# A change to a kernel

A Trainium2 kernel in raw Bass. Each change is traced through the code before it is run; then its result is given, and at the end why.

## The inputs

From the reference program:

~~~python
D_MODEL = 2048
BATCH = 1
SEQ = 256
DEPTH = 2
MIX_WIDTH = D_MODEL
SWA_WIDTH = MIX_WIDTH // 2
DN_WIDTH = MIX_WIDTH - SWA_WIDTH
HEAD_DIM = 64
N_Q_HEADS = SWA_WIDTH // HEAD_DIM
KV_GROUP = 8
N_KV_HEADS = N_Q_HEADS // KV_GROUP
WINDOW = 128
BLOCK = 128
ROPE_THETA = 10000.0
DN_HEAD_DIM = 128
DN_HEADS = DN_WIDTH // DN_HEAD_DIM
CONV_WIDTH = 4
CHUNK = 64
N_EXPERTS = 16
N_GROUPS = 4
EXPERTS_PER_GROUP = N_EXPERTS // N_GROUPS
TOP_K = 2
D_EXPERT = D_MODEL // 4
ALPHA = (2 * DEPTH) ** 0.25
BETA_INIT = (8 * DEPTH) ** -0.25
LN_EPS = 1e-5
RMS_EPS = 1e-6
SWA_KV_DIM = N_KV_HEADS * HEAD_DIM
DN_QKV_DIM = 3 * DN_WIDTH
PROJ_SIZES = (SWA_WIDTH, SWA_KV_DIM, SWA_KV_DIM, DN_QKV_DIM, DN_WIDTH, DN_HEADS, DN_HEADS)
PROJ_DIM = sum(PROJ_SIZES)
kernel_name = "hymba_swa_sink_gdn_grouped_moe_deepnorm"
_drawn_inputs = setup_inputs
def setup_inputs(seed: int = 0) -> dict:
    key = jax.random.key(seed)
    ks = jax.random.split(key, 20)
    f32 = jnp.float32
    def nrm(k, shape, scale):
        return jax.random.normal(k, shape, f32) * scale
    x = nrm(ks[0], (BATCH, SEQ, D_MODEL), 1.0)
    positions = jnp.broadcast_to(jnp.arange(SEQ, dtype=jnp.int32), (BATCH, SEQ))
    w_in = nrm(ks[1], (DEPTH, D_MODEL, PROJ_DIM), D_MODEL ** -0.5)
    attn_sinks = nrm(ks[2], (DEPTH, N_Q_HEADS), 0.5)
    conv_w = nrm(ks[3], (DEPTH, CONV_WIDTH, DN_QKV_DIM), CONV_WIDTH ** -0.5)
    a_log = jnp.log(jax.random.uniform(ks[4], (DEPTH, DN_HEADS), f32, 1.0, 16.0))
    dt = jnp.exp(jax.random.uniform(ks[5], (DEPTH, DN_HEADS), f32, math.log(1e-3), math.log(1e-1)))
    dt_bias = dt + jnp.log(-jnp.expm1(-dt))
    dn_norm_w = 1.0 + nrm(ks[6], (DEPTH, DN_HEAD_DIM), 0.02)
    w_out = nrm(ks[7], (DEPTH, MIX_WIDTH, D_MODEL), MIX_WIDTH ** -0.5 * BETA_INIT)
    ln1_g = 1.0 + nrm(ks[8], (DEPTH, D_MODEL), 0.02)
    ln1_b = nrm(ks[9], (DEPTH, D_MODEL), 0.02)
    router_w = nrm(ks[10], (D_MODEL, N_EXPERTS), D_MODEL ** -0.5)
    router_bias = nrm(ks[11], (N_EXPERTS,), 0.01)
    w_gate = nrm(ks[12], (DEPTH, N_EXPERTS, D_MODEL, D_EXPERT), D_MODEL ** -0.5)
    w_up = nrm(ks[13], (DEPTH, N_EXPERTS, D_MODEL, D_EXPERT), D_MODEL ** -0.5)
    w_down = nrm(ks[14], (DEPTH, N_EXPERTS, D_EXPERT, D_MODEL), D_EXPERT ** -0.5 * BETA_INIT)
    ln2_g = 1.0 + nrm(ks[15], (DEPTH, D_MODEL), 0.02)
    ln2_b = nrm(ks[16], (DEPTH, D_MODEL), 0.02)
    return {"x": x, "positions": positions, "w_in": w_in, "attn_sinks": attn_sinks,
            "conv_w": conv_w, "a_log": a_log, "dt_bias": dt_bias, "dn_norm_w": dn_norm_w,
            "w_out": w_out, "ln1_g": ln1_g, "ln1_b": ln1_b, "router_w": router_w,
            "router_bias": router_bias, "w_gate": w_gate, "w_up": w_up, "w_down": w_down,
            "ln2_g": ln2_g, "ln2_b": ln2_b}
def setup_inputs(seed=0):
    import zlib
    import numpy as np
    out = dict(_drawn_inputs(seed))
    spreads = {}
    factors = {'attn_sinks': 4.108, 'dn_norm_w': 3.969}
    for name, (base, spread) in spreads.items():
        noise = np.random.default_rng([zlib.crc32(name.encode()), seed]).standard_normal(out[name].shape)
        drawn = base * np.exp(spread * noise) if base else spread * noise
        out[name] = jnp.asarray(drawn.astype(out[name].dtype))
    for name, factor in factors.items():
        out[name] = (out[name] * factor).astype(out[name].dtype)
    return out
~~~

## The kernel

This version passes the check below. Parts that the changes do not touch are left out, as marked.

~~~python
import math
from contextlib import ExitStack
import numpy as np
import concourse.bass as bass
from concourse import mybir
F32 = mybir.dt.float32
F32R = mybir.dt.float32r
I32 = mybir.dt.int32
ACT = mybir.ActivationFunctionType
ALU = mybir.AluOpType
AX = mybir.AxisListType
P = 128
# ... lines 13 to 21 left out
class Signal:
    def __init__(self, sem, per):
        self.sem, self.per = sem, per
    def at(self, turn, n):
        return turn * self.per + n
class Steps:
    def __init__(self, eng, counted, turn):
        self.eng, self.counted, self.turn, self.n = eng, counted, turn, 0
# ... lines 30 to 32 left out
    def sync(self):
        self.eng.wait_ge(self.counted.sem, self.counted.at(self.turn, self.n))
# ... lines 35 to 37 left out
    def close(self):
        if self.counted.per != self.n:
            raise ValueError(f"{self.counted.sem.name} takes {self.n} steps a turn, not {self.counted.per}")
# ... lines 41 to 45 left out
def trunk(nc, x_in, positions, w_in, attn_sinks, conv_w, a_log, dt_bias, dn_norm_w, w_out, ln1_g, ln1_b,
# ... lines 47 to 58 left out
    n_exp = router_w.shape[1]
    F = w_gate.shape[3]
    FC = F // P
    EPG = n_exp // N_GROUPS
    EXTRA = 2 * T // SLOTS
    TURNS = n_exp + EXTRA
    assert n_exp % 2 == 0 and EXTRA % 2 == 0
    ALPHA = float((2 * depth) ** 0.25)
    HALF = n_dn // 2
    PANEL = 512
    PIECE = 4 * PANEL
    assert (T, NT, KC, HALF * P, FC) == (2 * P, 2, 16, PANEL, 4) and n_kv == 2 and dk == P
    off_kv = q_dim
    off_dn = q_dim + 2 * kv_dim
    off_z = off_dn + 3 * dn_dim
    off_ab = off_z + dn_dim
    assert 2 * n_dn == 16 and n_exp == 16
    IN_PANELS = [("kv", off_kv), ("q", 0), ("q", PANEL)]
    IN_PANELS += [("dn", off_dn + which * dn_dim + half * PANEL) for half in range(2) for which in range(3)]
    IN_PANELS += [("z", off_z), ("z", off_z + PANEL)]
    N_IN = len(IN_PANELS)
    N_OUT = D // PANEL
    MIX_PIECES = 4 * (N_IN - 1 + N_OUT)
    FAST = [1, 2, 3, 4, 5, 6, 7, 8, 9, 10, 13]
    N_FAST = len(FAST)
    HW = PANEL // 2
    PLAIN = [i for i in range(N_IN + N_OUT) if i not in FAST]
    ORDER = [(i, j) for i in range(1, N_IN) for j in range(4)]
    ORDER += [(i, j) for i in (N_IN, N_IN + 1) for j in range(2)]
    ORDER += [(i, j) for j in (2, 3) for i in (N_IN, N_IN + 1)]
    ORDER += [(i, j) for i in (N_IN + 2, N_IN + 3) for j in range(4)]
    assert len(ORDER) == MIX_PIECES
    SCATTER_BANKS = [4, 5, 6, 7, 1, 3, 4, 1]
    GATHER_BANKS = [0, 1, 3, 0]
    DOWN_ORDER = [1, 2, 3, 0]
    PART_BANKS = [4, 7]
    POOL_FINAL = [(0, 1024, 1536), (0, 1536, 2048), (1, 1792, 2048)]
    DVE_FINAL = [(0, 0, 512), (0, 512, 1024), (1, 0, 512), (1, 512, 1024), (1, 1024, 1536), (1, 1536, 1792)]
    NORM_BANKS = [4, 6, 7, 5]
    XT_BANKS = [[0, 1, 2, 3, 4, 5, 6, 7], [0, 1, 6, 7, 2, 3, 0, 1]]
    PAIR_OF_BANKS = {0: (0, 4), 11: (2, 3), 12: (0, 1), 14: (2, 3)}
    FAST_BANKS = {1: (1, 2, 3, 6), 13: (2, 3, 0, 1)}
    FAST_BANKS.update({i: (0, 1, 2, 3) for i in range(2, 11)})
    PRODUCTS = [("P1", 0, 0), ("P2", 1, 0), ("P6", 1, 1), ("P5", 2, 0), ("P7", 2, 1), ("P4", 3, 1), ("P3", 3, 0)]
    FIRST_IN_BANK = ("P1", "P2", "P5", "P4")
    TURNED = list(range(3, 9))
    SWAPPED = ("P5", "P7", "P4", "P3")
    EXP_SLOTS = 12
    PAIR_PIECES = 24
    EXTRA_SLOTS, FIRST = 4, 5
# ... lines 109 to 116 stand in the diff
    lead_last = {home: g for g, home in LEAD_HOME.items()}
    for g in range(LEAD + FIRST, LEAD_PIECES):
        late = g >= LEAD_PIECES - EXP_SLOTS
        usable = [home for home in range(LEAD + FIRST) if 3 * late <= home < LEAD or (LEAD <= home < LEAD + 2 and g < PAIR_PIECES + 16 and lead_last[home] < PAIR_PIECES)]
        LEAD_HOME[g] = min(usable, key=lambda home: lead_last[home])
        lead_last[LEAD_HOME[g]] = g
    LEAD_USES = [sum(home == s for home in LEAD_HOME.values()) for s in range(LEAD + FIRST)]
    assert all(uses <= 2 * LEAD_PAIRS for uses in LEAD_USES)
    PAIR_COUNTED = PAIR_PIECES - 2
    assert MIX_PIECES % RING == 0 and PAIR_PIECES == 2 * EXP_SLOTS
    MIX_USES = MIX_PIECES // RING
    GATHER_TURNS = ((0, 1), (2,), (3,), ())
    LEVELS = P.bit_length() - 1
    N_FLAGS = 3 * n_exp
    AB_AT, TAPS_AT, COLS_AT = T, T + 64, T + 64 + 12 * n_dn
    assert COLS_AT + 2 * depth * KC <= PANEL
    ctx = ExitStack()
    with ctx:
        def sb(name, shape, dt=F32):
            return ctx.enter_context(nc.sbuf_tensor(name, shape, dt))
        def signal(name, per):
            return Signal(ctx.enter_context(nc.semaphore(name)), per)
        ring = sb("ring", [P, RING + 2, PIECE])
        x_nat = sb("x_nat", [P, NT, D])
        x_t = sb("x_t", [P, KC * T])
        xT = x_t[:, :].rearrange("p (c t) -> p c t", c=KC)
        spare = ring[:, RING:RING + 2, :].rearrange("p r n -> p (r n)")
        def combined(m, which):
            at = (m % 2) * 6 * HW + which * 2 * HW
            return spare[:, at:at + 2 * HW].rearrange("p (a n) -> p a n", a=2)
        mix_acc = sb("mix_acc", [P, KC * T])
        mixT = mix_acc[:, :].rearrange("p (c t) -> p c t", c=KC)
        acc = mix_acc[:, :].rearrange("p (t d) -> p t d", t=NT)
        region_a = sb("region_a", [P, 7168])
        region_a_at = nc.sbuf_base - 4 * 7168
        probs = region_a[:, 0:6144].rearrange("p (h k) -> p h k", h=n_q)
        def dn_mat(i):
            return region_a[:, i * 1024:(i + 1) * 1024].rearrange("p (t h c) -> p t h c", t=NT, h=HALF)
        decay, l_t, a_t = (dn_mat(i) for i in range(3))
        inv_t = dn_mat(4)
        BLK = P // 2
        blocks = [slice(0, BLK), slice(BLK, P)]
        def dn_blocks(at):
            return region_a[:, at:at + 512].rearrange("p (t h c) -> p t h c", t=NT, h=HALF)
        inv_c, invt_c, masked = dn_blocks(3072), dn_blocks(3584), dn_blocks(5120)
        act_n = region_a[:, 0:PANEL]
        hid_n = region_a[:, PANEL:2 * PANEL]
        hid_t = region_a[:, 2 * PANEL:3 * PANEL].rearrange("p (f s) -> p f s", f=FC)
# ... lines 165 to 169 left out
        assert 1792 + 2 * D + NT * P <= 6144
        region_bq = sb("region_b", [P, 4 * PIECE])
        region_b, conv_sq = region_bq[:, 0:3 * PIECE], region_bq[:, 3 * PIECE:]
        kv_w = region_b[:, PIECE:PIECE + KC * 2 * kv_dim].rearrange("p (k n) -> p k n", k=KC)
        assert PIECE + KC * 2 * kv_dim <= 6144
# ... lines 175 to 243 left out
        before = sb("before", [P, EPG, EPG])
# ... lines 245 to 263 left out
        w_fold = w_rout[:, :, n_exp:2 * n_exp]
        ln1_cols = sb("ln1_cols", [P, 2, depth, KC])
        fold_parts = sb("fold_parts", [P, 2, n_exp])
        beta_w = sb("beta_w", [P, n_exp])
        sinks = sb("sinks", [P, n_q])
        a_log_b = sb("a_log_b", [P, n_dn])
        dt_b = sb("dt_b", [P, n_dn])
        dn_w = small(P)
        taps_nat = small(P, rows=4 * 3 * n_dn)
        taps = small(4 * 3 * n_dn)
        mx = small(NT, n_q)
        sink_e = small(NT, n_q)
        row_sum = small(NT, n_q)
        gates = small(10, NT, n_dn)
        g_nat = small(NT, n_dn)
        beta = small(NT, n_dn)
        gc = small(3, n_dn)
        gfac = small(4, n_dn)
        gate_rows = small(2, 64)
        gate_rows_t = small(P)
        rms = small(4, HALF)
        stats = sb("stats", [P, NT, D // PANEL, 6])
        mean_var = sb("mean_var", [P, NT, 2])
        ln2_cols = sb("ln2_cols", [P, 2, depth, KC])
        ln2_rows = region_b[0:2 * depth * KC, 0:P]
        ln_s = sb("ln_s", [P, 3, NT])
        r = sb("r", [P, 10, NT, n_exp])
        cmp_a = sb("cmp_a", [P, NT * N_GROUPS, EPG, EPG])
        cmp_b = sb("cmp_b", [P, NT * N_GROUPS, EPG, EPG])
        gr = sb("gr", [P, 3, NT, N_GROUPS])
        cum = sb("cum", [P, 2, N_FLAGS])
        flags = sb("flags", [P, N_FLAGS])
        ext = sb("ext", [P, 3, EXTRA])
        slot_of = sb("slot_of", [P, NT, TURNS + 2])
        gate_of = sb("gate_of", [P, NT, TURNS + 2])
        pairs_f = sb("pairs_f", [P, 1])
        pairs = sb("pairs", [P, depth + 1], I32)
        last_pairs = sb("last_pairs", [P, depth], I32)
        pair_n = sb("pair_n", [P, 1], I32)
        extra_n = sb("extra_n", [P, depth], I32)
        extra_e = sb("extra_e", [P, EXTRA + 2], I32)
        bank = [ctx.enter_context(nc.psum_tensor(f"bank{i}", [P, PANEL], F32)) for i in range(8)]
        consts = signal("consts", 0)
        pool_steps = signal("pool_steps", 0)
        rout_loaded = signal("rout_loaded", 0)
        x_loaded = [signal(f"x_loaded{t}", 0) for t in range(NT)]
        pos_loaded = signal("pos_loaded", 0)
        rope_act = signal("rope_act", 0)
        rope_dve = signal("rope_dve", 0)
        rope_steps = signal("rope_steps", 0)
        affine_steps = signal("affine_steps", 2 * NT)
        ring_free = signal("ring_free", 0)
        landed = [signal(f"landed{i}", 10 * (i % 2)) for i in range(EXP_SLOTS)]
        mix_landed = [signal(f"mix_landed{i}", 16 * MIX_USES) for i in range(RING)]
        kv_landed = [signal(f"kv_landed{i}", 16) for i in range(4)]
        sums_ready = signal("sums_ready", 4)
        combined_ready = signal("combined_ready", 4 * 4 * N_FAST)
        combined_free = signal("combined_free", 4 * N_FAST)
        fast_done = signal("fast_done", 4 * N_FAST)
        fast_copied = signal("fast_copied", N_FAST)
        fast_read = signal("fast_read", 3 * N_FAST)
        extra_landed = [signal(f"extra_landed{i}", LEAD_USES[EXP_SLOTS + i]) for i in range(EXTRA_SLOTS)]
        first_landed = [signal(f"first_landed{i}", LEAD_USES[LEAD + i]) for i in range(FIRST)]
        layer_open = signal("layer_open", 4)
        layer_open_dve = signal("layer_open_dve", 4)
        small_loaded = signal("small_loaded", 96)
        taps_done = signal("taps_done", 1)
        ln1_loaded = signal("ln1_loaded", 32)
        affine_loaded = signal("affine_loaded", 32)
        xt_done = signal("xt_done", 16)
        xt_act = signal("xt_act", 10)
        xt_dve = signal("xt_dve", 6)
        router_step = signal("router_step", 4)
        PARTS_READY, FOLDED, GAMMA_READ, RAW_LOGITS = 1, 2, 3, 4
        proj_done = signal("proj_done", 2 * len(PLAIN))
        proj_read = signal("proj_read", 4)
        z_read = signal("z_read", 2)
        ab_part_done = signal("ab_part_done", 1)
        ab_part_read = signal("ab_part_read", 1)
        ab_done = signal("ab_done", 1)
        ab_act = signal("ab_act", 3)
        ab_dve = signal("ab_dve", 2)
        g_ready = signal("g_ready", 1)
        roped = signal("roped", 3)
        tq_done = signal("tq_done", 5)
        tq_read = signal("tq_read", 5)
        score_done = signal("score_done", n_q)
        score_read = signal("score_read", n_q)
        max_ready = signal("max_ready", 1)
        exp_done = signal("exp_done", 1)
        probs_ready = signal("probs_ready", 2)
        pt_done = signal("pt_done", n_q)
        pt_read = signal("pt_read", n_q)
        pv_done = signal("pv_done", n_q)
        pv_read = signal("pv_read", n_q // 2)
        conv_ready = signal("conv_ready", 12)
        silu_done = signal("silu_done", 12)
        square_ready = signal("square_ready", 8)
        ss_done = signal("ss_done", 2)
        norm_sqrt = signal("norm_sqrt", 2)
        norm_inverted = signal("norm_inverted", 2)
        norm_spread = signal("norm_spread", 8)
        normed = signal("normed", 8)
        gc_done = signal("gc_done", 1)
        gc_dve = signal("gc_dve", 1)
# ... lines 369 to 452 left out
        exp_slot = [big_home[n // 2][:, n % 2 * PIECE:(n % 2 + 1) * PIECE] for n in range(EXP_SLOTS)]
# ... lines 454 to 460 left out
        lead_landed = landed + extra_landed + first_landed
# ... lines 462 to 571 left out
        def _(sp):
# ... lines 573 to 585 left out
            def load(n, counted, src):
                if n >= RING:
                    sp.wait_ge(ring_free.sem, counted + (EXP_SLOTS + n + 1 - RING))
# ... lines 589 to 605 left out
            def first_pair(counted, experts, l):
                for n in (19, 8):
                    sp.wait_ge(ring_free.sem, counted + (EXP_SLOTS + 52 - 55))
# ... lines 609 to 623 left out
            def wait_user(user, counted, ended):
                user_pair, user_n = user // PAIR_PIECES, user % PAIR_PIECES
                if user_n < PAIR_COUNTED:
                    sp.wait_ge(ring_free.sem, counted + (EXP_SLOTS + user_pair * PAIR_COUNTED + user_n + 1))
# ... lines 628 to 633 left out
            def big_piece(m, experts):
                le = experts[m % 2]
                w = (big_gate_v, big_up_v, big_down_v)[m // 4]
                sp.dma_start(big_home[m % BIG_HOMES], w[bass.ds(le, 1), :, m % 4 // 2, :].rearrange("a p f -> (a p) f"))\
                    .then_inc(landed[2 * (m % BIG_HOMES)].sem, 16)
            def wait_big_user(m, counted, ended):
                if m >= BIG_HOMES:
                    sp.wait_ge(ring_free.sem, counted + (EXP_SLOTS + 4 * ((m - BIG_HOMES) // 2 + 1)))
                elif m < BIG_HOMES - 2:
                    sp.wait_ge(ring_free.sem, counted + (EXP_SLOTS - PAIR_COUNTED + 4 * ((m + BIG_HOMES) // 2 + 1)))
                else:
                    sp.wait_ge(down_done.sem, ended * 4 + 4)
            def expert_pair(counted, ended, experts):
                for m in range(BIG_PIECES):
                    wait_big_user(m, counted, ended)
                    big_piece(m, experts)
            def last_expert_pair(counted, ended, experts):
                for n in range(PAIR_PIECES):
                    if n >= EXP_SLOTS:
# ... lines 653 to 655 left out
                    expert_piece(n, experts, (exp_slot[n % EXP_SLOTS], landed[n % EXP_SLOTS]), True)
            for l in range(depth):
                pairs0 = sp.value_load(pairs[0:1, bass.ds(l, 1)], min_val=l * n_exp // 2,
                                       max_val=depth * TURNS // 2) if l else 0
                first = sp.snap(l * (MIX_PIECES - 1) + pairs0 * PAIR_COUNTED) if l else 0
                def row(a):
                    return a[bass.ds(l, 1)].rearrange("a n -> (a n)").partition_broadcast(P)
                if l:
                    sp.wait_ge(ring_free.sem, first + (EXP_SLOTS - 6))
                    for j in range(4):
                        load_kv(l, j)
                for n, (i, j) in enumerate(ORDER):
                    if i < N_IN:
                        c0 = IN_PANELS[i][1]
                        load(n, first, w_in_v[bass.ds(l, 1), :, 4 * j:4 * j + 4, c0:c0 + PANEL]
                             .rearrange("a p k n -> (a p) k n"))
                    else:
                        c0 = (i - N_IN) * PANEL
                        load(n, first, w_out_v[bass.ds(l, 1), :, 4 * j:4 * j + 4, c0:c0 + PANEL]
                             .rearrange("a p k n -> (a p) k n"))
                    if (i, j) == (1, 3):
                        sp.wait_ge(layer_open.sem, layer_open.at(l, 4))
                        sp.sem_inc(open_seen.sem, 1)
                        sp.dma_start(w_ab[:, :, :], w_in_v[bass.ds(l, 1), :, :, off_ab - 16:off_ab + 16]
                                     .rearrange("a p k n -> (a p) k n")).then_inc(small_loaded.sem, 16)
                        sp.dma_start(taps_nat[:, :], conv_w[bass.ds(l, 1)].rearrange("a w (c p) -> (a w c) p", p=P))\
                            .then_inc(small_loaded.sem, 16)
                        if l == 0:
                            sp.dma_start(b_rout[:, :], router_bias.partition_broadcast(P)).then_inc(rout_loaded.sem, 16)
                            sp.dma_start(w_rout[:, :, 0:n_exp], router_w.rearrange("(p k) e -> p k e", p=P))\
                                .then_inc(rout_loaded.sem, 16)
                        else:
                            sp.dma_start(w_rout[:, :, 0:n_exp], router_w.rearrange("(p k) e -> p k e", p=P))\
                                .then_inc(rout_loaded.sem, 16)
                        if l == 0:
                            for w, a in enumerate((ln1_g, ln1_b)):
                                sp.dma_start(ln1_cols[:, w], a.rearrange("l (p k) -> p l k", p=P))\
                                    .then_inc(rout_loaded.sem, 16)
                        for dst, src in ((sinks, attn_sinks), (a_log_b, a_log), (dt_b, dt_bias), (dn_w, dn_norm_w)):
                            sp.dma_start(dst[:, :], row(src)).then_inc(small_loaded.sem, 16)
                    if i == N_IN + 3:
                        early = (l * n_exp, l * n_exp + 1)
                        if j == 0:
                            sp.wait_ge(to_done.sem, to_done.at(l, 4))
                            sp.dma_start(ln1_par[:, 0, :], row(ln1_g)).then_inc(ln1_loaded.sem, 16)
                            sp.dma_start(ln1_par[:, 1, :], row(ln1_b)).then_inc(ln1_loaded.sem, 16)
                        elif j == 1:
                            sp.wait_ge(o_ready.sem, o_ready.at(l, 2))
                        for m in ((), (0, 18), (), (1, 2, 12, 16, 17))[j]:
                            expert_piece(m, early, lead_home(m))
                first_e = first + (MIX_PIECES - 1)
                first_pair(first_e, (l * n_exp, l * n_exp + 1), l)
                for g in range(LEAD + FIRST, LEAD_PIECES):
                    lead_piece(g, first_e, pairs0, l)
                for m in range(BIG_PIECES):
# ... lines 711 to 721 stand in the diff
                def listed(j):
                    return [l * n_exp + sp.value_load(extra_e[0:1, bass.ds(j * 2 + i, 1)], min_val=0, max_val=n_exp - 1)
                            for i in range(2)]
                with sp.If(more > 0):
                    with sp.Fori(0, more) as j:
                        expert_pair(first_e + (n_exp // 2 - 1 + j) * PAIR_COUNTED, pairs0 + (n_exp // 2 - 2 + j), listed(j))
                last_expert_pair(first_e + (n_exp // 2 - 1 + more) * PAIR_COUNTED, pairs0 + (n_exp // 2 - 2 + more),
                                 listed(more))
                sp.wait_ge(down_done.sem, pairs0 * 4 + 8)
                sp.dma_start(ln_par[:, 0, :], row(ln2_g)).then_inc(affine_loaded.sem, 16)
                sp.dma_start(ln_par[:, 1, :], row(ln2_b)).then_inc(affine_loaded.sem, 16)
            def store(t, lo, hi):
                sp.dma_start(out[0, t * P:(t + 1) * P, lo:hi], x_nat[:, t, lo:hi]).then_inc(stored.sem, 16)
            sp.wait_ge(final_ready.sem, 2)
            store(0, 0, 1024)
            sp.wait_ge(final_added.sem, 2)
            store(0, 1024, 2048)
            sp.wait_ge(final_ready.sem, 4)
            store(1, 0, 1024)
            sp.wait_ge(final_ready.sem, 6)
            sp.wait_ge(final_added.sem, 3)
            store(1, 1024, 2048)
            sp.wait_ge(stored.sem, 16 * 4)
        @block.tensor
        def _(pe):
            pe.wait_ge(consts.sem, 1)
            def transposes(g, src, dst):
                for j in range(4):
                    last = pe.transpose(dst[:, j * P:(j + 1) * P], src(j), ident[:, :])
                return last
            def spin(b, n):
                for _ in range(n):
                    pe.matmul(bank[b][:, 0:192], ident[:, :], win_mask[:, 0:192], start=True, stop=True)
            def turn_x(g, rnd, dst):
                t, c = g // 4, 4 * (g % 4)
                transposes(g, lambda j: x_nat[:, t, (c + j) * P:(c + j + 1) * P], dst).then_inc(xt_done.sem, 1)
            for l in range(depth):
                pairs0 = pairs1 if l else 0
                def arrived(n):
                    pe.wait_ge(mix_landed[n % RING].sem, mix_landed[n % RING].at(l, 16 * (n // RING + 1)))
                def turn_tile(t):
                    for g in range(4 * t, 4 * t + 4):
                        opened = (layer_open, layer_open_dve)[g % 4 // 2]
                        pe.wait_ge(opened.sem, opened.at(l, 2 * t + g % 2 + 1))
                        turn_x(g, 0, bank[XT_BANKS[0][g]])
                turn_tile(0)
                owed = [0]
                def settle(m):
                    if owed[0]:
# ... lines 771 to 948 left out
                assert not owed_units
# ... lines 950 to 1038 left out
                for half in range(2):
# ... lines 1040 to 1126 left out
                    assert not left or left[0][0] > 10
# ... lines 1128 to 1210 left out
                def gather(q, b, turn):
                    if turn == 0:
# ... lines 1213 to 1220 left out
                                          start=(t == 0), stop=(t == NT - 1))
                    m.then_inc(gather_done.sem, 1)
                def scatter(i, pieces, frees=0):
                    for n in pieces:
                        t, c = n // 4, n % 4
                        if n >= 6:
                            pe.wait_ge(scat_added.sem, scat_added.at(i + l, 1 if n == 6 else 5))
                        m = pe.matmul(bank[SCATTER_BANKS[n]][:, :], scat[:, t, :], y_hi[:, c * PANEL:(c + 1) * PANEL],
                                      start=True, stop=False)
                        if frees and n == pieces[0]:
                            m.then_inc(ring_free.sem, frees)
                        pe.matmul(bank[SCATTER_BANKS[n]][:, :], scat[:, t, :], y_lo[:, c * PANEL:(c + 1) * PANEL],
                                  start=False, stop=True).then_inc(scat_put.sem, 1)
                spin(6, 4)
                def residual(t, c):
                    return pe.matmul(bank[4 * t + c][:, :], ident[:, :], acc[:, t, c * PANEL:(c + 1) * PANEL],
                                     start=True, stop=False)
                def column_out(q, m):
                    c = DOWN_ORDER[m]
                    cols = slice(c * PANEL, (c + 1) * PANEL)
                    pe.wait_ge(y_ready.sem, (q + (l + 1)) * 4 + (m + 1))
                    for t in range(NT):
                        if t and m == 3:
                            residual(1, c)
                        hi = pe.matmul(bank[4 * t + c][:, :], scat[:, t, :], y_hi[:, cols], start=m < 3, stop=False)
                        if t == 0 and m < 2:
                            hi.then_inc(ring_free.sem, 2)
                        pe.matmul(bank[4 * t + c][:, :], scat[:, t, :], y_lo[:, cols], start=False, stop=True)\
                            .then_inc(scat_put.sem, 1)
                def down_by_column(q, here, weights):
                    for m, c in enumerate(DOWN_ORDER):
                        n = 16 + 2 * m
                        if m == 1:
                            pe.wait_ge(scat_ready.sem, q + (l + 2))
                            pe.wait_ge(scat_added.sem, scat_added.at(q + l, 8))
                            residual(0, DOWN_ORDER[3]).then_inc(ring_free.sem, 2)
                        here(n)
                        here(n + 1)
                        pe.wait_ge(scat_added.sem, scat_added.at(q + l, c + 1 if c else 7))
                        for f in range(FC):
                            if m == 3 and f == 2:
                                column_out(q, 2)
                            for e in range(2):
                                rows = slice(e * SLOTS, (e + 1) * SLOTS)
                                mm = pe.matmul(bank[4 + c][rows, :], hid_t[:, f, rows],
                                               weights(n + e)[:, f * PANEL:(f + 1) * PANEL],
                                               start=(f == 0), stop=(f == FC - 1))
                        mm.then_inc(down_done.sem, 1)
# ... lines 1269 to 1278 stand in the diff
                            return lead_home(turn * PAIR_PIECES + n)[0]
                        if last:
# ... lines 1281 to 1287 stand in the diff
                            return
                        if turn == LEAD_PAIRS:
                            home = n % EXP_SLOTS
                            use = n // EXP_SLOTS + 1
                        else:
                            g = turn * PAIR_PIECES + n
                            home, use = LEAD_HOME[g], len(lead_before(g)) + 1
                        if home < EXP_SLOTS and home % 2 == 0:
                            pe.wait_ge(landed[home].sem, (uses + use) * 16)
                        else:
                            pe.wait_ge(lead_landed[home].sem, lead_landed[home].at(l, use + 2 * LEAD_PAIRS * (turn == LEAD_PAIRS)) * 16)
                    if not first:
                        pe.wait_ge(scat_ready.sem, q + (l + 1))
                        pe.wait_ge(scat_added.sem, scat_added.at(q + (l - 1), 8))
                    pe.wait_ge(pick2_ready.sem, q + (l + 1))
                    for w in range(2):
                        if w and not first:
                            pe.wait_ge(y_ready.sem, (q + (l + 1)) * 4)
                            scatter(q, range(2), frees=2)
                        for j in range(4):
                            n = 8 * w + 2 * j
                            if w == 0:
                                for b in GATHER_TURNS[j]:
                                    gather(q, b, turn)
                            here(n)
                            here(n + 1)
                            if w == 0:
                                pe.wait_ge(gather_read.sem, gather_read.at(q, j + 1))
                            for kk in range(4):
                                k = 4 * j + kk
                                for e in range(2):
                                    rows = slice(e * SLOTS, (e + 1) * SLOTS)
                                    m = pe.matmul(bank[2 + w][rows, :],
                                                  xg_half[k // 8][:, k % 8 * P + rows.start:k % 8 * P + rows.stop],
                                                  weights(n + e)[:, kk * PANEL:(kk + 1) * PANEL],
                                                  start=(k == 0), stop=(k == KC - 1))
                                    if first and k == 0 and w == 1 and e == 0:
                                        m.then_inc(ring_free.sem, 2)
                            m.then_inc(*((ring_free.sem, 2) if j < 3 else (gateup_done.sem, 1)))
                    pe.wait_ge(scat_ready.sem, q + (l + 1))
                    for t in range(NT):
                        m = pe.transpose(bank[0][:, t * P:(t + 1) * P], pick2[:, t, :], ident[:, :])
                        if t == 0:
                            m.then_inc(ring_free.sem, 2)
                    for t in range(NT):
                        m = pe.matmul(bank[0][:, NT * P:NT * P + 2], pick2[:, t, :], gate_col[:, t, :],
                                      start=(t == 0), stop=(t == NT - 1))
                    if first:
                        m.then_inc(scat_put.sem, 8)
                    if first:
                        pe.wait_ge(y_ready.sem, (q + (l + 1)) * 4)
                    else:
                        scatter(q, range(2, 5))
                    pe.wait_ge(hid_ready.sem, q + 1)
                    if not first:
                        scatter(q, [5])
                    for f in range(FC):
                        m = pe.transpose(bank[2][:, f * P:(f + 1) * P], hid_n[:, f * P:(f + 1) * P], ident[:, :])
                    m.then_inc(hidt_done.sem, 1)
                    if not first:
                        scatter(q, [6, 7])
                    pe.wait_ge(hidt_read.sem, q + 1)
                    if last:
                        down_by_column(q, here, weights)
                        return
                    for f in range(FC):
                        n = 16 + 2 * f
                        here(n)
                        here(n + 1)
                        for c in DOWN_ORDER:
                            if f == 0:
                                pe.wait_ge(scat_added.sem, scat_added.at(q + l, c + 1 if c else 7))
                            for e in range(2):
                                rows = slice(e * SLOTS, (e + 1) * SLOTS)
                                m = pe.matmul(bank[4 + c][rows, :], hid_t[:, f, rows],
                                              weights(n + e)[:, c * PANEL:(c + 1) * PANEL],
                                              start=(f == 0), stop=(f == FC - 1))
                            if f == FC - 1:
                                m.then_inc(down_done.sem, 1)
                        if f < FC - 1:
                            m.then_inc(ring_free.sem, 2)
                    if turn == LEAD_PAIRS - 1:
                        pe.wait_ge(scat_added.sem, scat_added.at(q + l, 8))
                        for home in range(EXP_SLOTS):
                            pe.sem_inc(landed[home].sem, 16 * (2 * LEAD_PAIRS - LEAD_USES[home]))
                pair_turn(pairs0, turn=0)
                pe.wait_ge(moe_open.sem, l + 1)
                pairs1 = pe.value_load(pairs[0:1, bass.ds(l + 1, 1)], min_val=n_exp // 2, max_val=depth * TURNS // 2)
# ... lines 1376 to 1384 stand in the diff
        def _(act):
            act.wait_ge(consts.sem, 1)
            def take_x(layer, t, groups=(0, 1)):
                for g in [4 * t + i for i in groups]:
                    act.wait_ge(xt_done.sem, xt_done.at(layer, g + 1))
                    src = bank[XT_BANKS[0][g]]
                    if layer == 0:
                        m = act.activation(xT[:, g % 4 * 4:g % 4 * 4 + 4, t * P:(t + 1) * P],
                                           src[:, :].rearrange("p (c t) -> p c t", c=4), ACT.Copy)
                    else:
                        for j in range(4):
                            c = g % 4 * 4 + j
                            m = act.activation(xT[:, c, t * P:(t + 1) * P], src[:, j * P:(j + 1) * P], ACT.Identity,
                                               scale=ln2_cols[:, 0, layer - 1, c:c + 1],
                                               bias=ln2_cols[:, 1, layer - 1, c:c + 1])
                    m.then_inc(xt_act.sem, 1)
            for t in range(NT):
                act.wait_ge(x_loaded[t].sem, 16)
                act.sem_inc(layer_open.sem, 2)
                act.sem_inc(layer_open_dve.sem, 2)
                take_x(0, t)
            for l in range(depth):
                s = Steps(act, act_steps, l)
                def read_x(g, rnd, src):
                    t, c = g // 4, 4 * (g % 4)
                    act.wait_ge(xt_done.sem, xt_done.at(l, 8 * rnd + g + 1))
                    act.activation(xT[:, c:c + 4, t * P:(t + 1) * P],
                                   src[:, :].rearrange("p (c t) -> p c t", c=4), ACT.Copy).then_inc(xt_act.sem, 1)
                if l == 0:
                    act.wait_ge(rope_dve.sem, 1)
                    act.activation(sin_t[:, :, :], ang[:, 1], ACT.Sin).then_inc(rope_act.sem, 1)
                    act.activation(cos_t[:, :, :], ang[:, 2], ACT.Sin).then_inc(rope_act.sem, 1)
                def copy_first(f):
                    act.wait_ge(fast_done.sem, fast_done.at(l, 4 * f + 1))
                    if f or l:
                        act.wait_ge(fast_read.sem, fast_read.at(l, 3 * f - 2))
                    act.activation(first_product[:, :], bank[FAST_BANKS[FAST[f]][0]][:, 0:HW], ACT.Copy)\
                        .then_inc(fast_copied.sem, 1)
                def read_q(g):
                    act.wait_ge(tq_done.sem, tq_done.at(l, g + 2))
                    act.activation(q_t[:, g // 2 * 4:g // 2 * 4 + 4, g % 2 * P:(g % 2 + 1) * P],
                                   bank[(6, 7, 5, 6)[g]][:, :].rearrange("p (c t) -> p c t", c=4), ACT.Copy)\
                        .then_inc(tq_read.sem, 1)
                act.wait_ge(tq_done.sem, tq_done.at(l, 1))
                act.activation(k_t[:, :, :].rearrange("p v t -> p (v t)"), bank[5][:, :], ACT.Copy)\
                    .then_inc(tq_read.sem, 1)
                copy_first(0)
                act.wait_ge(consts.sem, 2)
# ... lines 1433 to 1568 left out
                pairs0 = pairs1 if l else 0
# ... lines 1570 to 1574 left out
                gather_out(pairs0)
                act.wait_ge(moe_open.sem, l + 1)
                pairs1 = act.value_load(pairs[0:1, bass.ds(l + 1, 1)], min_val=n_exp // 2, max_val=depth * TURNS // 2)
                def pair_turn(q, last, first=False):
                    if first:
                        act.wait_ge(route_ready.sem, l + 1)
                    act.wait_ge(gateup_done.sem, q * 2 + 1)
                    act.activation(act_n, bank[2][:, :], ACT.Silu).then_inc(silu_ready.sem, 1)
                    act.wait_ge(hidt_done.sem, q + 1)
                    act.activation(hid_t[:, :, :].rearrange("p f s -> p (f s)"), bank[2][:, :], ACT.Copy)\
                        .then_inc(hidt_read.sem, 1)
                    act.wait_ge(scat_put.sem, scat_put.at(q + l, 8))
                    for e in range(2):
                        rows = slice(e * SLOTS, (e + 1) * SLOTS)
                        act.activation(slot_gate[rows, :], bank[0][rows, NT * P + e:NT * P + e + 1], ACT.Copy)
                    act.activation(scat_rows[:, :], bank[0][:, 0:NT * P], ACT.Copy).then_inc(scat_ready.sem, 1)
                    act.wait_ge(scat_ready.sem, q + (l + 2))
                    for n, c in enumerate(DOWN_ORDER):
                        act.wait_ge(down_done.sem, q * 4 + (n + 1))
                        act.activation(y_hi[:, c * PANEL:(c + 1) * PANEL], bank[4 + c][:, :], ACT.Copy,
                                       scale=slot_gate[:, 0:1]).then_inc(hi_ready.sem, 1)
                    if not last:
                        gather_out(q + 1)
                last_pair = act.value_load(last_pairs[0:1, bass.ds(l, 1)], min_val=n_exp // 2 - 1,
                                           max_val=depth * TURNS // 2)
                pair_turn(pairs0, False, first=True)
                with act.Fori(pairs0 + 1, last_pair) as q:
                    pair_turn(act.snap(q * 1), False)
                pair_turn(last_pair, True)
# ... lines 1604 to 1628 left out
        def _(dve):
            tt, ts, stt = dve.tensor_tensor, dve.tensor_scalar, dve.scalar_tensor_tensor
            dve.sem_inc(ring_free.sem, EXP_SLOTS)
# ... lines 1632 to 1647 left out
            for l in range(depth):
# ... lines 1649 to 2203 left out
                pairs0 = pairs1 if l else 0
# ... lines 2205 to 2227 left out
                def pair_turn(pair, q, first=False, second=False, last=False):
                    if not first:
                        add_scattered(q, range(2), begin=second)
                    dve.wait_ge(gateup_done.sem, q * 2 + 2)
                    dve.wait_ge(silu_ready.sem, q + 1)
                    tt(hid_n.rearrange("p (f q) -> p q f", f=FC), bank[3][:, :].rearrange("p (q f) -> p q f", f=FC),
                       act_n.rearrange("p (q f) -> p q f", f=FC), ALU.mult).then_inc(hid_ready.sem, 1)
                    if first:
                        dve.wait_ge(scat_put.sem, scat_put.at(q + l, 8))
                        dve.sem_inc(scat_added.sem, 8)
                    else:
                        add_scattered(q, range(2, 8), begin=second)
                    pick_gates(pair * 2 + 2)
                    pick_pair(pair * 2 + 2).then_inc(pick2_ready.sem, 1)
                    for n, c in enumerate(DOWN_ORDER):
                        if last and n == 3:
                            column_stats(2)
                        dve.wait_ge(hi_ready.sem, q * 4 + (n + 1))
                        cols = slice(c * PANEL, (c + 1) * PANEL)
                        stt(out=y_lo[:, cols], in0=bank[4 + c][:, :], scalar=slot_gate[:, 0:1], in1=y_hi[:, cols],
                            op0=ALU.mult, op1=ALU.subtract).then_inc(y_ready.sem, 1)
                        if last and n in (1, 2):
                            column_stats(n - 1)
                pair_turn(0, pairs0, first=True)
                pair_turn(1, dve.snap(pairs0 + 1) if l else 1, second=True)
                with dve.Fori(2, last_of) as pair:
                    pair_turn(pair, dve.snap(pairs0 + pair))
                pair_turn(last_of, dve.snap(pairs0 + last_of), last=True)
# ... lines 2256 to 2330 left out
~~~

## The check

Each version is built for the chip and then run in the instruction-level simulator with its race detector on. The run must end, and the outputs must be finite and agree with the reference within bounds. A version can fail by a data race, a semaphore race, a deadlock, NaN or inf, wrong values, a read of memory that it has not written, or a refusal by the build. The simulator fills memory that was never written with NaN and refuses most reads of bytes that still belong to an earlier tile.

## Change 1, to the kernel above

~~~diff
--- before.py
+++ after.py
@@ -109,8 +109,9 @@
     LEAD = EXP_SLOTS + EXTRA_SLOTS
     LEAD_SLOTS = list(range(1, 8)) + list(range(9, LEAD - 1)) + [0, 8, LEAD - 1]
     BIG_HOMES, BIG_PIECES = EXP_SLOTS // 2, PAIR_PIECES // 2
-    LEAD_PAIRS = 4
+    LEAD_PAIRS = 6
     LEAD_PIECES = LEAD_PAIRS * PAIR_PIECES
+    assert LEAD_PAIRS + 2 == n_exp // 2
     FIRST_ONCE = (11, 13, 14, 15, 7)
     LEAD_HOME = {g: LEAD + i for i, g in enumerate(FIRST_ONCE)}
     LEAD_HOME.update(zip([g for g in range(LEAD + FIRST) if g not in FIRST_ONCE], LEAD_SLOTS))
@@ -711,11 +712,8 @@
                     if m < BIG_HOMES:
                         wait_user(max(lead_last[2 * m], lead_last[2 * m + 1]), first_e, pairs0)
                     else:
-                        wait_big_user(m, first_e + 4 * PAIR_COUNTED, pairs0 + 3)
-                    big_piece(m, (l * n_exp + 8, l * n_exp + 9))
-                with sp.Fori(0, n_exp // 2 - 6) as e:
-                    expert_pair(first_e + 5 * PAIR_COUNTED + e * PAIR_COUNTED, pairs0 + 4 + e,
-                                (l * n_exp + 10 + e * 2, l * n_exp + 11 + e * 2))
+                        wait_big_user(m, first_e + LEAD_PAIRS * PAIR_COUNTED, pairs0 + LEAD_PAIRS - 1)
+                    big_piece(m, (l * n_exp + 2 * LEAD_PAIRS, l * n_exp + 2 * LEAD_PAIRS + 1))
                 sp.wait_ge(route_ready.sem, l + 1)
                 sp.sem_inc(route_seen.sem, 1)
                 more = sp.value_load(extra_n[0:1, bass.ds(l, 1)], min_val=0, max_val=EXTRA // 2)
@@ -1269,10 +1267,10 @@
                         if m in (1, 2):
                             column_out(q, m - 1)
                     column_out(q, 3)
-                def pair_turn(q, turn=4, last=False):
+                def pair_turn(q, turn=LEAD_PAIRS, last=False):
                     first = turn == 0
                     uses = q * 2 if turn == LEAD_PAIRS else pairs0 * 2
-                    if l or turn == 4:
+                    if l or turn == LEAD_PAIRS:
                         uses = pe.snap(uses)
                     def weights(n):
                         if turn < LEAD_PAIRS:
@@ -1281,7 +1279,7 @@
                             return exp_slot[n % EXP_SLOTS]
                         return big_home[(n // 4 * 2 + n % 2) % BIG_HOMES][:, n // 2 % 2 * PIECE:(n // 2 % 2 + 1) * PIECE]
                     def here(n):
-                        if turn == 4 and not last:
+                        if turn == LEAD_PAIRS and not last:
                             if n // 2 % 2 == 0:
                                 m = n // 4 * 2 + n % 2
                                 pe.wait_ge(landed[2 * (m % BIG_HOMES)].sem, (uses + (m // BIG_HOMES + 1)) * 16)
@@ -1376,9 +1374,9 @@
                 last_pair = pe.value_load(last_pairs[0:1, bass.ds(l, 1)], min_val=n_exp // 2 - 1,
                                           max_val=depth * TURNS // 2)
                 pair_turn(pe.snap(pairs0 + 1) if l else 1, turn=1)
-                for turn in (2, 3):
+                for turn in range(2, LEAD_PAIRS):
                     pair_turn(pe.snap(pairs0 + turn) if l else turn, turn=turn)
-                with pe.Fori(pairs0 + 4, last_pair) as q:
+                with pe.Fori(pairs0 + LEAD_PAIRS, last_pair) as q:
                     pair_turn(pe.snap(q * 1))
                 pair_turn(last_pair, last=True)
         @block.scalar
~~~

### Trace

1. The hunks in order.
 - Constants: `LEAD_PAIRS` goes from 4 to 6, so `LEAD_PIECES` goes from 96 to 144. `LEAD_HOME`, `lead_last` and `LEAD_USES` are recomputed, and an assert is added.
 - SP: the big-piece waits are rebased to `first_e + 6 * PAIR_COUNTED` and `pairs0 + 5`, with experts 12 and 13. The `Fori` over `n_exp // 2 - 6` is gone.
 - PE `pair_turn`: the default turn, the `uses` snap and the `here` branch now test `LEAD_PAIRS`. These touch the `landed` semaphores and the weight homes.
 - PE driver: unrolled turns 2 to 5, then a `Fori` from `pairs0 + 6`.

2. Assert: 6 + 2 == 16 // 2 holds. The mapping has 144 pieces: 21 initial homes, then the minimum of `lead_last` for g = 21..143. Homes 16 and 17 can be reused only while g < 40, so about 140 pieces spread over 16 homes, near 9 each. `uses <= 2 * LEAD_PAIRS` allows 12. From g = 132 the homes 0 to 2 are excluded, leaving 13 homes for 12 pieces. The assert closes this.

3. Are all experts still fetched, once each? Lead pairs 0..5 cover experts 0..11. The big pieces use `2 * LEAD_PAIRS`, hence experts 12 and 13 as pair 6. The old loop at e = 0, 1 fetched pairs 5 and 6, experts 10..13; lead pair 5 now takes 10 and 11. The listed pairs start at `n_exp // 2 - 1 + j` = 7 + j, and the last is 7 + more. PE runs turns 0..5, then q from pairs0 + 6 up to `last_pair`, which is at least pairs0 + 7. With no extras that is one trip, q = pairs0 + 6, then the last. The sequences agree.

4. Do the SP waits hang after the removed loop? For m >= 6, the wait is `counted + (EXP_SLOTS + 4 * ((m - BIG_HOMES) // 2 + 1))` with `counted` at pair 6: m = 6 needs 4 increments of that pair, m = 11 needs 12. A pair gives `PAIR_COUNTED` = 22, and the first 12 belong to pieces whose homes are already filled. For m < 6, `wait_user` looks at lead pairs only, which PE runs before pair 6. For pair 7 + j, m < 4 waits on `first_e + (7 + j) * 22 + 12 - 22 + ...`, inside pair 6 + j; m = 4, 5 need `down_done` at `ended * 4 + 4` with `ended` = pairs0 + 6 + j, so pair 6 + j complete. No cycle appears. The bodies of `lead_piece`, `lead_home` and `lead_before` are left out and are not judged.

5. Even homes on PE. After turn 5 PE executes
`pe.sem_inc(landed[home].sem, 16 * (2 * LEAD_PAIRS - LEAD_USES[home]))`,
so each of the homes 0..11 reaches 12 units of 16 from the lead part. A big pair adds 2 to each even home (m and m + 6), and `last_expert_pair` adds 2 to every home. For an even home the wait is `(uses + ...) * 16` with `uses` = 2 * q in later turns and 2 * pairs0 in the lead turns. At q = 6 in layer 0 it expects 12 + 1, then 12 + 2. In layer 1 the base is 2 * pairs0, and with no extras layer 0 left 12 + 2 + 2 = 16 = 2 * 8. Even homes stay exact.

6. Odd homes on PE. Which constant carries their layer base? The wait is
`pe.wait_ge(lead_landed[home].sem, lead_landed[home].at(l, use + 2 * LEAD_PAIRS * (turn == LEAD_PAIRS)) * 16)`
and `at` is `turn * self.per + n`. The declaration, untouched, reads
`landed = [signal(f"landed{i}", 10 * (i % 2)) for i in range(EXP_SLOTS)]`.
So an odd home has 10 units per layer. Count the actual units: big pieces increment only `landed[2 * (m % BIG_HOMES)]`, an even one, so an odd home gets the padded lead part plus 2 from the last pair. Before the change that was 8 + 2 = 10, equal to the constant. Now it is 12 + 2 = 14. The constant did not follow.

7. Layer 0 by hand, home 1. The base is 0, lead use k waits for 16k. The last pair waits for (12 + 1) * 16 = 208 and (12 + 2) * 16 = 224. These match the increments, so layer 0 is sound and the semaphore ends at 224.

8. Layer 1 by hand, home 1. `LEAD_SLOTS` begins with 1, so piece g = 0 lies in home 1. `here(0)` at turn 0 takes `use` = 1 and waits for (10 + 1) * 16 = 176. The semaphore stood at 224 before SP issued the layer-1 DMA into that home, so the wait passes with no increment of this transfer. Uses 2, 3 and 4 wait for 192, 208 and 224, all already met. Use 5 waits for 240, which only use 1's landing supplies. In general the wait is four transfers behind. In the last turn it asks for (10 + 12 + 1) * 16 = 368, while that transfer brings the count to (14 + 12 + 1) * 16 = 432.

9. Does something else order the read? PE next executes `pe.matmul(bank[2 + w][rows, :], ..., weights(n + e)[...])` on that slot. `ring_free` is raised by PE to allow refills, so it orders PE's old reads before the new DMA, not the DMA before the new reads. Other waits nearby name other homes' semaphores. The Trainium skill page on DMA states that DMAs on the same engine or queue are not ordered in completion, and that only the full increment of a transfer's semaphore shows its data landed. A sound wait on an even neighbour therefore proves nothing for home 1. `pick2_ready` and `gather_read` follow DVE and ACT work, with no printed tie to these weight DMAs.

10. Could it surface as another kind first? Stale slot bytes are finite weights of layer 0 or earlier pieces, so no NaN follows directly; wrong values are possible if a transfer is late. Waits already satisfied cannot hang. PE's padding increment in layer 1 may also meet unfinished increments on an odd home, but only after turn 5, well after the first unordered read.

11. Remaining places: the `hid_t`, `y_hi` and bank uses of the unrolled turns 4 and 5 follow the same non-first branch as turns 2 and 3, with counts taken from q. ACT and DVE loop over q at run time and contain no printed `LEAD_PAIRS`. No buffer grows.

12. Forecast: the build and layer 0 should go through. In layer 1 the odd weight homes are read behind waits met by layer 0's increments. That pair of accesses is unordered on every schedule, so the race detector should report a DMA write against a PE read in SBUF. Wrong values rank behind it, being dependent on timing.

Verdict before the run: it fails with a data race (chance of passing: 4 in 100).

### Result

The version failed with a data race.

~~~text
RaceCondition: Single-core race (core 0)
READ(region_b) without proper synchronization with prior op WRITE(region_b) that updates landed1 to 256, but this READ only waited on landed1 >= 240. The prior op is SDMA packets on HWDGE queue of SP (qSPDynamicHW) engines 0,1,2,3,4,5,6,7,8,9,10,11,12,13,14,15 (#349 on engine 0).
Prior Instruction I-1836 :  SP DMACopy wait:S[ring_free]>=R[SP_tmp_1833] out=[dt.float32@region_b_set+2048:[[8192, 128], [1, 2048]]] in=[dt.float32@in_w_down_dram_set+17829888:[[8192, 128], [1, 2048]]] queue=qSPDynamicHW mode=Copy oob_is_err=True cce_op=AluOpType.bypass single_packet=False ant_dge_precooked=True  update:S[landed1]+=16
Current Instruction I-9883 :  PE Matmult out=[dt.float32@bank5_set+32768:[[512, 64], [1, 512]]] in=[dt.float32@region_b_set+2560:[[8192, 128], [1, 512]], dt.float32@region_a_set+1344:[[7168, 128], [1, 64]]] start_tensor_calc=False stop_tensor_calc=False tile_size=(128, 64) tile_position=(0, 64) 
~~~

## Trying a fix

Step 6 found it. The message's `landed1` write to 256 is (14 + 2) * 16: layer 1, home 1, second use. The base of 10 asks only (10 + 2) * 16 = 192; the credited 240, likely from another wait, is still one transfer short.

~~~diff
--- before.py
+++ after.py
@@ -315,5 +315,5 @@
         affine_steps = signal("affine_steps", 2 * NT)
         ring_free = signal("ring_free", 0)
-        landed = [signal(f"landed{i}", 10 * (i % 2)) for i in range(EXP_SLOTS)]
+        landed = [signal(f"landed{i}", (2 * LEAD_PAIRS + 2) * (i % 2)) for i in range(EXP_SLOTS)]
         mix_landed = [signal(f"mix_landed{i}", 16 * MIX_USES) for i in range(RING)]
         kv_landed = [signal(f"kv_landed{i}", 16) for i in range(4)]
~~~

The base becomes 14, so home 1's second use in layer 1 waits for 256 and its last-pair uses for 432 and 448, exactly what the increments reach. Layer 0 and the even homes keep their counts. No semaphore or buffer is added. The remaining risk is a second fault in the left-out `lead_piece` and `wait_user` lines, or in the padding increments of layer 1, which the early race could have hidden. Chance of passing: 88 in 100.

The patched version passed the check.

The pass confirms that the larger base ends the reported race and, in that run, showed no second fault in the remapped homes, the rebased waits or the padding. It does not show which wait gave PE its credit, which the try marked as likely; the patched version was not run on a chip. The patch cures the fault: the waits now name the transfers they read. It gives up nothing of the change, and the printed lines show no other place to mend.

## Why change 1 failed

The DMA page of the Trainium skill gives the rule: only the full increment of a transfer shows that its data landed, so a wait that alone orders the read must ask for a count that the other increments which may come first cannot reach. Before the change 8 + 2 units matched the base of 10, which protected these reads. A chip would be harmed whenever the transfer is late, because PE would multiply by the slot's old bytes; not run.

The trace in hindsight. The forecast was right. Step 6 decided it, and steps 7 and 8 carried it to layer 1; all three hold. The result reports use 2 of home 1, where the trace led with use 1. Use 1 was not unordered there: the credited 240 is (14 + 1) * 16, its own landing. Step 9 goes too far where a wait on an even neighbour "proves nothing": by the same skill page each engine's semaphore increment lands after all earlier writes of that engine, so a full wait on a later transfer of the same queue over the same engines also covers an earlier one. That could account for the credited 240, which the run does not show. It does not cover the reported transfer, piece 21, because the pieces that PE waited for before it in that turn were issued earlier. Step 4 left the body of `lead_piece` unjudged; the pass of the patched version, one line away from the failing one, settles the doubt over the new homes and rebased waits for the simulator. Step 10's early padding increment cannot occur in the patched version, where PE has waited for every lead use before it pads, so that pass says nothing about it under the old base. Step 10 also names the old bytes too narrowly: `kv_w` begins at column `PIECE` of `region_b`, where the message places home 1, so before use 1 the slot can hold data of the mixer.

To carry over. When a change alters how much a semaphore is raised per layer, by transfers or by an engine's own increments, recount its units for a whole layer and compare them with the `per` constant in its declaration, then test the first waits of the second layer, since layer 0 has base 0 and hides the error.
